# A change to a kernel

A Trainium2 kernel in raw Bass. Each change is traced through the code before it is run; then its result is given, and at the end why.

## The inputs

From the reference program:

~~~python
D_MODEL = 2048
BATCH = 1
SEQ = 256
DEPTH = 1
GRID_W = 64
CTX_LEN = 256
HEAD_DIM = 128
N_Q_HEADS = 16
N_KV_HEADS = 4
Q_PER_KV = N_Q_HEADS // N_KV_HEADS
ATTN_WIDTH = N_Q_HEADS * HEAD_DIM
KV_WIDTH = N_KV_HEADS * HEAD_DIM
N_FOURIER_GROUPS = 4
FOURIER_GROUP_DIM = 256
FOURIER_WIDTH = N_FOURIER_GROUPS * FOURIER_GROUP_DIM
N_BRANCHES = 2
Q_END = ATTN_WIDTH
K_END = Q_END + KV_WIDTH
V_END = K_END + KV_WIDTH
F_END = V_END + FOURIER_WIDTH
IN_WIDTH = F_END + N_BRANCHES * D_MODEL
D_FF = 4 * D_MODEL
N_MOD = 6
Q_BLOCK = 128
ROPE_THETA = 10000.0
ROPE_AXIS_PAIRS = HEAD_DIM // 4
EPS = 1e-6
kernel_name = 'hybrid_gqa_fnet_adaln_prefix_block'
_drawn_inputs = setup_inputs
def setup_inputs(seed: int = 0) -> dict:
    key = jax.random.key(seed)
    ks = jax.random.split(key, 17)
    def nrm(k, shape, scale):
        return jax.random.normal(k, shape, dtype=jnp.float32) * scale
    return {
        'x': nrm(ks[0], (BATCH, SEQ, D_MODEL), 1.0),
        'c': nrm(ks[1], (BATCH, D_MODEL), 1.0),
        'ctx': nrm(ks[2], (BATCH, CTX_LEN, D_MODEL), 1.0),
        'c_ctx': nrm(ks[3], (D_MODEL,), 1.0),
        'w_ada': nrm(ks[4], (DEPTH, D_MODEL, N_MOD * D_MODEL), 0.5 * D_MODEL ** -0.5),
        'b_ada': nrm(ks[5], (DEPTH, N_MOD * D_MODEL), 0.02),
        'norm1_g': 1.0 + nrm(ks[6], (DEPTH, D_MODEL), 0.02),
        'w_in': nrm(ks[7], (DEPTH, D_MODEL, IN_WIDTH), D_MODEL ** -0.5),
        'q_norm_g': 1.0 + nrm(ks[8], (DEPTH, HEAD_DIM), 0.02),
        'k_norm_g': 1.0 + nrm(ks[9], (DEPTH, HEAD_DIM), 0.02),
        'w_attn_o': nrm(ks[10], (DEPTH, ATTN_WIDTH, D_MODEL), ATTN_WIDTH ** -0.5),
        'w_fourier': nrm(ks[11], (DEPTH, FOURIER_WIDTH, D_MODEL), FOURIER_WIDTH ** -0.5),
        'w_out': nrm(ks[12], (DEPTH, D_MODEL, D_MODEL), D_MODEL ** -0.5),
        'norm2_g': 1.0 + nrm(ks[13], (DEPTH, D_MODEL), 0.02),
        'w1': nrm(ks[14], (DEPTH, D_MODEL, D_FF), D_MODEL ** -0.5),
        'w2': nrm(ks[15], (DEPTH, D_FF, D_MODEL), D_FF ** -0.5),
        'final_norm_g': 1.0 + nrm(ks[16], (D_MODEL,), 0.02),
    }
def setup_inputs(seed=0):
    import zlib
    import numpy as np
    out = dict(_drawn_inputs(seed))
    spreads = {}
    factors = {'ctx': 6.324,
     'norm1_g': 8.0,
     'q_norm_g': 8.0,
     'k_norm_g': 8.0,
     'norm2_g': 5.904,
     'final_norm_g': 2.914}
    for name, (base, spread) in spreads.items():
        noise = np.random.default_rng([zlib.crc32(name.encode()), seed]).standard_normal(out[name].shape)
        drawn = base * np.exp(spread * noise) if base else spread * noise
        out[name] = jnp.asarray(drawn.astype(out[name].dtype))
    for name, factor in factors.items():
        out[name] = (out[name] * factor).astype(out[name].dtype)
    return out
~~~

## The kernel

This version passes the check below. Parts that the changes do not touch are left out, as marked.

~~~python
from contextlib import ExitStack
import numpy as np
import concourse.bass as bass
from concourse import mybir
F32 = mybir.dt.float32
F32R = mybir.dt.float32r
ALU = mybir.AluOpType
ACT = mybir.ActivationFunctionType
AX = mybir.AxisListType
P = 128
D = 2048
T = 256
TB = T // P
KT = D // P
HD = 128
NH = 16
NKV = 4
QPK = NH // NKV
DFF = 4 * D
FW = 1024
FG = 256
NC = 1024
HC = 512
EPS = 1e-6
SCALE = HD ** -0.5
K0, V0, FO0, GA0, GF0 = 2048, 2560, 3072, 4096, 6144
RAW = 8
SPL = 4
AHEAD = 2
CHUNKS = [("K", 8), ("V", 8), ("F", 16), ("Q0", 16), ("Q1", 16), ("GA0", 16), ("GA1", 16),
          ("GF0", 16), ("GF1", 16), ("A0", 16), ("B0", 8), ("A1", 16), ("B1", 8), ("O0", 16), ("O1", 16)]
CI = {name: i for i, (name, _) in enumerate(CHUNKS)}
MODS = ["S0", "C0", "S1", "C1"]
MOD_BANKS = {"S0": (0, 1), "C0": (2, 3), "S1": (4, 7), "C1": (4, 7)}
K_AMONG = {("S1", 9): 1, ("S1", 15): 1}
TILES, _k = [], 0
for _name in MODS:
    for _n in range(KT):
        TILES.append((_name, _n))
        for _ in range(K_AMONG.get((_name, _n), 0)):
            TILES.append(("K", _k))
            _k += 1
MODS_END = len(TILES)
for _name, _n in CHUNKS:
    TILES += [(_name, k) for k in range(_k if _name == "K" else 0, _n)]
LAST = {name: m for m, (name, _) in enumerate(TILES)}
FIRST = {name: TILES.index((name, 0)) for name in LAST}
M1 = len(TILES)
N1 = DFF // NC
M2 = M1 + N1 * KT
N2 = DFF // P * (D // NC)
CI1 = len(CHUNKS)
ADA_COLS = [6, 7, 8, 9, 4, 5, 10, 11]
STREAM = []
ADA_AT = {}
ADA_END = {}
_units, _n = 0.0, 0
for _m, (_name, _k) in enumerate(TILES):
    STREAM.append(("M", _m, 0))
    _units += 0.0 if _m < MODS_END + 2 else 2.0 if _name in "KV" else 1.0
    ADA_AT[_m] = []
    while _n < 128 and _n < _units * 0.62:
        ADA_AT[_m].append(_n)
        STREAM.append(("A", _n // KT, _n % KT))
        if _n % KT == KT - 1:
            ADA_END[_m] = _n // KT
        _n += 1
assert _n == 128
S1 = len(STREAM)
STREAM_AT = {("M", m): i for i, (kind, m, _) in enumerate(STREAM) if kind == "M"}
SQX = {8 + 2 * n: n for n in range(4)}
XN = {16 + n: n for n in range(4)}
TAB_K = 21
MOD_COLS = {LAST[name] + (2 if p < 3 else 1): p for p, name in enumerate(MODS)}
XTR = {22 + 2 * n: (("x", "c")[n % 2], n // 2) for n in range(16)}
MODULATE = {}
for _k in range(8):
    MODULATE.setdefault(TILES.index(("K", _k)) - (2 if _k < 4 else 0 if _k == 4 else 1), []).append(_k)
FOUR1 = {FIRST["Q0"] + 1 + d: d for d in range(8)}
FOUR2 = {FIRST["Q0"] + 9 + g: g for g in range(4)}
KTR = {FIRST["V"] + 6 + t: t for t in range(4)}
ROPE_Q = {FIRST[f"Q{c}"] + 17 + g: (c, g) for c in range(2) for g in range(4)}
QTR = {FIRST[f"Q{c}"] + 19 + g: (c, g) for c in range(2) for g in range(4)}
UNITS = NH * TB
SLOT0 = FIRST["Q1"] + 8
SLOTS = {SLOT0 + 2 * u: u for u in range(UNITS + 3)}
OH = {SLOT0 + 2 * UNITS + 1 + g: g for g in range(4)}
OL = {SLOT0 + 2 * (UNITS + 2) + g: g for g in range(4)}
MTR = {FIRST["B0"] + 10 + g: (0, g) for g in range(4)} | {FIRST["O0"] + 1 + g: (1, g) for g in range(4)}
XS_NOW = 3
G1_LOAD, G2_LOAD, X_LOAD = FIRST["Q0"] + 24, FIRST["A0"] + 4, FIRST["A1"] + 20
ADA_SUM = {m + 1: jc for m, jc in ADA_END.items()}
ADA_SUM = {min(m, M1 - 1): jc for m, jc in ADA_SUM.items()}
MISC = [("vec", 0)]
for _m in range(M1):
    if _m in MOD_COLS:
        MISC.append(("mod", MOD_COLS[_m]))
    if _m in XTR:
        MISC.append(XTR[_m])
    if _m in ADA_SUM:
        MISC += [("ada", ADA_SUM[_m], h) for h in range(1 if ADA_SUM[_m] < 4 else 2)]
    if _m in KTR:
        MISC.append(("k", KTR[_m]))
    if _m in FOUR1:
        MISC.append(("four1", FOUR1[_m]))
    if _m in FOUR2:
        MISC.append(("four2", FOUR2[_m]))
    if _m in QTR:
        MISC.append(("q", QTR[_m]))
    if _m in MTR:
        MISC.append(("m", MTR[_m]))
MISC += [("xs", g) for g in range(8)]
MISC_AT, _uses = {}, {4: 0, 5: 0, 6: 0, 7: 0}
_busy_from = next(i for i, k in enumerate(MISC) if k == ("q", (0, 3))) + 1
_busy_to = next(i for i, k in enumerate(MISC) if k == ("m", (0, 0)))
_turn = 0
for _i, _key in enumerate(MISC):
    if _key[0] in ("vec", "mod", "x", "c"):
        _b = (5, 6)[_i % 2]
    elif _busy_from <= _i < _busy_to:
        _b = 5
    else:
        _b = (5, 6, 7)[_turn % 3]
        _turn += 1
    MISC_AT[_key] = (_b, _uses[_b])
    _uses[_b] += 1
HI = [("f", g) for g in range(4)] + [("o", g) for g in range(4)]
HI += [("m", k) for k in MTR.values()] + [("xs", k) for k in range(KT)]
HI_AT = {key: i + 1 for i, key in enumerate(HI)}
def block_program(nc, x, c, ctx_, c_ctx, w_ada, b_ada, norm1_g, w_in, q_norm_g, k_norm_g,
                  w_attn_o, w_fourier, w_out, norm2_g, w1, w2, final_norm_g,
                  identity, dft, rope_c, rope_s, out):
    with ExitStack() as stack:
        base = (nc.sbuf_base + 63) // 64 * 64
# ... lines 135 to 141 left out
        def place(name, shape, dt, region, skip=0):
            return nc.alloc_sbuf_tensor_at(name, shape, dt, offset=where[region] + skip)
        def little(name, shape, dt=F32):
            t = nc.alloc_sbuf_tensor_at(name, shape, dt, offset=small[0])
            n = 4
            for d in shape[1:]:
                n *= d
            small[0] += (n + 31) // 32 * 32
            return t
# ... lines 151 to 157 left out
        hT = [place(f"hT{i}", [P, KT, T], F32R, "h", i * 16384) for i in range(2)]
        cT = [place(f"cT{i}", [P, KT, T], F32R, "c", i * 16384) for i in range(2)]
# ... lines 160 to 167 left out
        xhT = place("xhT", [P, KT, T], F32, "q")
        chT = place("chT", [P, KT, T], F32, "f")
        modrow = place("modrow", [4, NC], F32, "p")
        hmod = place("hmod", [P, 2, 2, T], F32, "p", 4096)
# ... lines 172 to 193 left out
        dft_sb = place("dft_sb", [P, TB, 3 * FG], F32, "g1")
# ... lines 195 to 206 left out
        mods = little("mods", [P, 2, KT, 2])
        gain1 = little("gain1", [P, KT, 2])
# ... lines 209 to 234 left out
        bank = [stack.enter_context(nc.psum_tensor(f"bank{i}", [P, HC], F32)) for i in range(8)]
        def sem(name):
            return stack.enter_context(nc.semaphore(name))
# ... lines 238 to 241 left out
        dft_in = sem("dft_in")
# ... lines 243 to 260 left out
        gain_ready = sem("gain_ready")
        h_hi = sem("h_hi")
        h_tmp = sem("h_tmp")
        h_lo = sem("h_lo")
# ... lines 265 to 299 left out
        def misc_wait_full(eng, key):
            b, n = MISC_AT[key]
            eng.wait_ge(misc_full[b], n + 1)
            return bank[b]
        def misc_wait_freed(eng, key):
            b, n = MISC_AT[key]
            eng.wait_ge(misc_free[b], n + 1)
        def wait_bank(eng, ci, last, b):
            if b < 3:
                eng.wait_ge(bank_full, 3 * ci + b + 1)
            else:
                eng.wait_ge(gemm_done, last + 1)
        @block.sync
        def _(sp):
            def slot_free(s):
                if s < RAW:
                    return
                kind, a, k = STREAM[s - RAW]
                if kind == "M":
                    sp.wait_ge(wl_done, a + 1)
                else:
                    sp.wait_ge(mac_step, a * KT + k + 1)
            def tile_source(m):
# ... lines 323 to 334 left out
                return {"A": w_attn_o, "B": w_fourier, "O": w_out}[name[0]][r, n * NC:(n + 1) * NC]
            for s, (kind, a, k) in enumerate(STREAM):
                if kind == "M" and a == G1_LOAD:
                    b, n = MISC_AT["four2", 3]
# ... lines 339 to 347 left out
                if kind == "M":
                    src = tile_source(a)
                else:
                    src = w_ada[k * P:(k + 1) * P, ADA_COLS[a] * NC:(ADA_COLS[a] + 1) * NC]
                dst = raw[:, s % RAW, :]
                if kind == "M" and TILES[a][0] in "KV":
                    dst = dst.rearrange("p (t n) -> p t n", t=2)
                sp.dma_start(dst, src).then_inc(raw_full[s % RAW], 16)
            def load_w1(i, k):
                s = S1 + k
                if isinstance(i, int) and i == 0 and k < RAW:
                    slot_free(s)
                else:
                    sp.wait_ge(wl_done, i * KT + (M1 + k - RAW + 1))
                sp.dma_start(raw[:, s % RAW, :], w1[k * P:(k + 1) * P, bass.ts(i, NC)])\
                    .then_inc(raw_full[s % RAW], 16)
# ... lines 364 to 368 left out
            with nc.sync.Fori(0, N2 // 8) as g:
                for j in range(8):
                    sp.wait_ge(wl_done, g * 8 + (M2 + j - RAW + 1))
                    sp.dma_start(raw[:, (S1 + j) % RAW, :],
                                 w2[bass.ds(g * 512 + (j // 2) * P, P), (j % 2) * NC:(j % 2 + 1) * NC])\
                        .then_inc(raw_full[(S1 + j) % RAW], 16)
            sp.wait_ge(x1_ready, 8)
            sp.dma_start(fgrow[:], final_norm_g.partition_broadcast(P)).then_inc(fg_in, 16)
            for b in range(TB):
                sp.wait_ge(res_ready, b + 1)
                sp.dma_start(out[b * P:(b + 1) * P, :], res[:, b, :]).then_inc(stored, 16)
            sp.wait_ge(stored, 16 * TB)
        @block.gpsimd
        def _(pool):
            nc.gpsimd.memset(ones[:], 1.0).then_inc(const_set, 1)
            nc.gpsimd.memset(cc4[:, 4 * KT:].bitcast(F32), 0.0).then_inc(const_set, 1)
            nc.gpsimd.memset(half_neg[:], -0.5).then_inc(const_set, 1)
            pool.wait_ge(const_set, 3)
            steps = [0]
            def then(ins):
                steps[0] += 1
                ins.then_inc(pool_step, 1)
                pool.wait_ge(pool_step, steps[0])
            def rstd(result, total, mean, width, n):
                then(nc.gpsimd.tensor_scalar(mean, total, 1.0 / width, EPS, ALU.mult, ALU.add))
                return nc.gpsimd.tensor_tensor(result, mean, half_neg[:, 0:n], ALU.pow)
            pool.wait_ge(sqx_ready, 4)
            rstd(rsx[:], ssx[:], msum[:, 0:4], D, 4).then_inc(rstd_ready, 1)
            pool.wait_ge(sqk_ready, 16)
            pool.wait_ge(rstd_ready, 1)
            rstd(rsk[:], ssk[:], msum[:], HD, 16).then_inc(rstd_ready, 1)
            for ch in range(2):
                pool.wait_ge(sqq_ready, 16 * (ch + 1))
                pool.wait_ge(rstd_ready, 2 + ch)
                then(rstd(rsq[:, ch, :], ssq[:, ch, :], msum[:], HD, 16))
                then(nc.gpsimd.tensor_scalar(qs[:, ch, :], rsq[:, ch, :], SCALE, None, ALU.mult))
                nc.gpsimd.tensor_scalar(nqs[:, ch, :], qs[:, ch, :], -1.0, None, ALU.mult).then_inc(rstd_ready, 1)
            for parts, result, seen, n in ((ss1, rs1, sq1_ready, 4), (ss2, rs2, sq2_ready, 5)):
                pool.wait_ge(seen, 8)
                pool.wait_ge(rstd_ready, n)
                then(nc.gpsimd.tensor_tensor(parts[:, :, 0:2], parts[:, :, 0:2], parts[:, :, 2:4], ALU.add))
                then(nc.gpsimd.tensor_tensor(msum2[:, 0:2], parts[:, :, 0], parts[:, :, 1], ALU.add))
                rstd(result[:], msum2[:, 0:2], msum2[:, 2:4], D, 2).then_inc(rstd_ready, 1)
        @block.scalar
        def _(act):
            act.dma_start(ident[:], identity).then_inc(ident_in, 16)
            for r in (0, 2):
                act.dma_start(pair_sum[r:r + 2, :], identity[0:2, 0:2]).then_inc(ident_in, 16)
            act.dma_start(rows[0:16, :], c.rearrange("(r n) -> r n", n=P)).then_inc(vec_in, 16)
            act.dma_start(rows[16:32, :], c_ctx.rearrange("(r n) -> r n", n=P)).then_inc(vec_in, 16)
            act.dma_start(rows[32:48, :], norm1_g.rearrange("(r n) -> r n", n=P)).then_inc(vec_in, 16)
            act.dma_start(rows[48:64, :], norm2_g.rearrange("(r n) -> r n", n=P)).then_inc(vec_in, 16)
            act.dma_start(rows[64:96, :], b_ada[0:2 * D].rearrange("(r n) -> r n", n=P)).then_inc(vec_in, 16)
            act.dma_start(rows[96:128, :], b_ada[3 * D:5 * D].rearrange("(r n) -> r n", n=P)).then_inc(vec_in, 16)
            act.dma_start(xt[:], x.rearrange("(b p) n -> p b n", p=P)).then_inc(x_in, 16)
            act.dma_start(ct[:], ctx_.rearrange("(b p) n -> p b n", p=P)).then_inc(ctx_in, 16)
            act.dma_start(ropeC[:], rope_c.rearrange("(b p) n -> p b n", p=P)).then_inc(rope_in, 16)
            act.dma_start(ropeS[:], rope_s.rearrange("(b p) n -> p b n", p=P)).then_inc(rope_in, 16)
            act.dma_start(gq[:, 0, :], q_norm_g.partition_broadcast(P)).then_inc(rope_in, 16)
            act.dma_start(gq[:, 1, :], k_norm_g.partition_broadcast(P)).then_inc(rope_in, 16)
            act.dma_start(dft_sb[:], dft.rearrange("(b p) n -> p b n", p=P)).then_inc(dft_in, 16)
            b0 = misc_wait_full(act, ("vec", 0))
            nc.scalar.activation(cols[:], b0[:, 0:P], ACT.Copy).then_inc(misc_free[MISC_AT["vec", 0][0]], 1)
            misc_wait_freed(act, ("vec", 0))
            nc.scalar.activation(th[:], cols[:, 0:2 * KT].rearrange("p (v k) -> p v k", v=2), ACT.Tanh, scale=0.5)\
                .then_inc(tanh_ready, 1)
            act.wait_ge(cc_ready, 1)
            nc.scalar.activation(cc4[:, 0:4 * KT].rearrange("p (k v) -> p k v", v=4)[:, :, 0:2], cc[:], ACT.Copy)\
                .then_inc(cc4_hi, 1)
            def split_hi(m_wait, slot_wait, s, m, n_raw):
                act.wait_ge(raw_full[s % RAW], n_raw)
                if slot_wait is not None:
                    act.wait_ge(gemm_done, slot_wait)
                nc.scalar.activation(wh[:, m % SPL, :], raw[:, s % RAW, :], ACT.Copy).then_inc(wh_done, 1)
            def modulate_hi(k):
                act.wait_ge(gain_ready, 1 if k < 4 else 2)
                for src, dst, vv in ((xhT, hT, 0), (chT, cT, 1)):
                    misc_wait_freed(act, (("x", "c")[vv], k))
                    for f in (2 * k, 2 * k + 1):
                        nc.scalar.activation(dst[0][:, f, :], src[:, f, :], ACT.Identity,
                                             bias=mods[:, 0, f, vv:vv + 1], scale=gain1[:, f, vv:vv + 1])\
                            .then_inc(h_hi, 1)
            def evacuate(name, func, dest, **kw):
                for b in range(4):
                    wait_bank(act, CI[name], LAST[name], b)
                    nc.scalar.activation(dest(b), bank[b][:], func, **kw).then_inc(bank_free, 1)
            def cut(t, col):
                return lambda b: t[:, b % 2, col + b // 2 * HC:col + (b // 2 + 1) * HC]
            def squares(src, junk, total, seen, n):
                for h in range(4):
                    if n + h:
                        act.wait_ge(seen, n + h)
                    nc.scalar.activation(junk(h), src(h), ACT.Square, accum_out=total(h)).then_inc(seen, 1)
            def post(m):
                name, k = TILES[m]
                if m in SQX:
                    n = SQX[m]
                    t, arrived = ((xt, x_in), (ct, ctx_in))[n // 2]
                    act.wait_ge(arrived, 16)
                    if n:
                        act.wait_ge(sqx_ready, n)
                    nc.scalar.activation(junk_x[:], t[:, n % 2, :], ACT.Square, accum_out=ssx[:, n:n + 1])\
                        .then_inc(sqx_ready, 1)
                if name in MODS and k == KT - 1:
                    p = MODS.index(name)
                    act.wait_ge(gemm_done, m + 1)
                    if p:
                        misc_wait_full(act, ("mod", p - 1))
                    for half in range(2):
                        nc.scalar.activation(modrow[:, half * HC:(half + 1) * HC], bank[MOD_BANKS[name][half]][0:4, :],
                                             ACT.Copy).then_inc(modrow_ready, 1)
                if m in XTR:
                    key = XTR[m]
                    b = misc_wait_full(act, key)
                    dst = {"x": xhT, "c": chT}[key[0]]
                    nc.scalar.activation(dst[:, 2 * key[1]:2 * key[1] + 2, :].rearrange("p f t -> p (f t)"), b[:],
                                         ACT.Copy).then_inc(misc_free[MISC_AT[key][0]], 1)
                if m == LAST["K"]:
                    misc_wait_freed(act, ("x", 7))
                    evacuate("K", ACT.Copy, lambda b: kraw[:, b, :])
                if 0 <= m - LAST["K"] - 1 < 4:
                    t = m - LAST["K"] - 1
                    if t == 0:
                        act.wait_ge(bank_free, 4 * CI["K"] + 4)
                        act.wait_ge(const_set, 3)
                    squares(lambda h: kraw[:, t, h * HD:(h + 1) * HD], lambda h: krot[:, t, h * HD:(h + 1) * HD],
                            lambda h: ssk[:, 4 * t + h:4 * t + h + 1],
                            sqk_ready, 4 * t)
                if m == LAST["V"]:
                    misc_wait_freed(act, ("c", 7))
                    evacuate("V", ACT.Copy, lambda b: v[:, b, :])
                if m in KTR:
                    t = KTR[m]
                    b = misc_wait_full(act, ("k", t))
                    nc.scalar.activation(kT[:, :, t * P:(t + 1) * P], b[:].rearrange("p (h t) -> p h t", h=NKV),
                                         ACT.Copy).then_inc(misc_free[MISC_AT["k", t][0]], 1)
# ... lines 505 to 578 left out
                        .then_inc(hi_done, 1)
                for ch in range(2):
                    if m == LAST[f"O{ch}"]:
                        for b in range(4):
                            n = 4 * ch + b
                            act.wait_ge(x1_ready, n + 1)
                            if n:
                                act.wait_ge(sq1_ready, n)
                            nc.scalar.activation(junk_1[:, b, :], cut(x1, ch * NC)(b), ACT.Square,
                                                 accum_out=ss1[:, b % 2, 2 * ch + b // 2:2 * ch + b // 2 + 1])\
                                .then_inc(sq1_ready, 1)
            def modulate2_hi(g):
                b = misc_wait_full(act, ("xs", g))
                for j in range(2):
                    f = 2 * g + j
                    nc.scalar.activation(h2T[0][:, f, :], b[:, j * T:(j + 1) * T], ACT.Identity,
                                         bias=mods2[:, 0, f:f + 1], scale=gain2[:, f:f + 1]).then_inc(hi_done, 1)
            for m, (name, k) in enumerate(TILES):
                for f2 in MODULATE.get(m, []):
                    modulate_hi(f2)
                s = STREAM_AT["M", m]
                split_hi(m, m - SPL + 1 if m >= SPL else None, s, m, 16 * (s // RAW + 1))
                if m >= AHEAD:
                    post(m - AHEAD)
            def hi_1(i, k):
                s = S1 + k
                split_hi(None, i * KT + (M1 + k - SPL + 1), s, k, i * (16 * KT // RAW) + 16 * (s // RAW + 1))
            def hidden(i, g):
                act.wait_ge(hT_full, i * 4 + (g + 1))
                nc.scalar.activation(hid[:, bass.ds(i * 8 + 2 * g, 2), :], bank[4 + g][:].rearrange("p (f t) -> p f t", f=2),
                                     ACT.Square).then_inc(hid_ready, 1)
            for k in range(KT):
                hi_1(0, k)
                if k < AHEAD:
                    post(M1 - AHEAD + k)
                if k == AHEAD - 1:
                    for g in range(XS_NOW):
                        modulate2_hi(g)
                if AHEAD <= k and XS_NOW + k - AHEAD < 8:
                    modulate2_hi(XS_NOW + k - AHEAD)
            with nc.scalar.Fori(1, N1) as i:
# ... lines 620 to 623 left out
            def hi_2(g, j):
                s = S1 + j
                if j % 4 == 0:
                    q = j // 4
                    if not (isinstance(g, int) and g == 0):
                        act.wait_ge(gemm_done, g * 8 + (M2 + j - 4))
                    nc.scalar.activation(hidS[0][:, q, :, :], hid[:, bass.ds(g * 4 + 2 * q, 2), :], ACT.Copy)\
                        .then_inc(hs_hi, 1)
                split_hi(None, g * 8 + (M2 + j - SPL + 1), s, j,
                         g * (16 * 8 // RAW) + 16 * ((s + (M2 - M1)) // RAW + 1))
# ... lines 634 to 649 left out
        def _(dve):
            steps = [0]
            def then(ins):
                steps[0] += 1
                ins.then_inc(dve_step, 1)
                dve.wait_ge(dve_step, steps[0])
            dve.wait_ge(tanh_ready, 1)
            then(nc.vector.tensor_scalar(th[:], th[:], 1.0, 0.5, ALU.add, ALU.mult))
            nc.vector.tensor_tensor(cc[:].rearrange("p k v -> p v k"), th[:],
                                    cols[:, 0:2 * KT].rearrange("p (v k) -> p v k", v=2), ALU.mult).then_inc(cc_ready, 1)
            dve.wait_ge(cc4_hi, 1)
            cc4_k = cc4[:, 0:4 * KT].rearrange("p (k v) -> p k v", v=4)
            nc.vector.tensor_tensor(cc4_k[:, :, 2:4], cc[:], cc4_k[:, :, 0:2].bitcast(F32), ALU.subtract)\
                .then_inc(cc4_ready, 1)
            def rope_tables(which):
                pair = gq[:, which, :].rearrange("p (j two) -> p j two", two=2)
                for t in range(TB):
                    then(nc.vector.tensor_tensor(tabC[:, t, :], ropeC[:, t, :], gq[:, which, :], ALU.mult))
                    s_in = ropeS[:, t, :].rearrange("p (j two) -> p j two", two=2)
                    s_out = tabS[:, t, :].rearrange("p (j two) -> p j two", two=2)
                    for e in range(2):
                        then(nc.vector.tensor_tensor(s_out[:, :, e], s_in[:, :, e], pair[:, :, 1 - e], ALU.mult))
            def mod_columns(p):
                half, kind = divmod(p, 2)
                b = misc_wait_full(dve, ("mod", p))
                f = slice(8 * half, 8 * half + 8)
                bias = cols[:, 64 + 16 * kind + 8 * half:72 + 16 * kind + 8 * half]
                mine = b[:, 0:16].rearrange("p (f v) -> p f v", v=2)
                for vv in range(2):
                    ins = nc.vector.tensor_tensor(mods[:, kind, f, vv], mine[:, :, vv], bias, ALU.add)
                    if vv == 0:
                        then(ins)
                ins.then_inc(misc_free[MISC_AT["mod", p][0]], 1)
                if kind == 1:
                    misc_wait_freed(dve, ("mod", p))
                    for vv in range(2):
                        g = cols[:, 32 + 8 * half:40 + 8 * half]
                        ins = nc.vector.scalar_tensor_tensor(gain1[:, f, vv], mods[:, 1, f, vv], 1.0, g, ALU.add, ALU.mult)
                        if vv == 0:
                            then(ins)
                    ins.then_inc(gain_ready, 1)
            def modulate_lo(k):
                for vv, (src, dst) in enumerate(((xhT, hT), (chT, cT))):
                    n = 2 * k + vv
                    misc_wait_freed(dve, (("x", "c")[vv], k))
                    dve.wait_ge(gain_ready, 1 if k < 4 else 2)
                    if n >= 2:
                        dve.wait_ge(h_lo, n - 1)
                    for j in range(2):
                        f = 2 * k + j
                        nc.vector.tensor_scalar(hmod[:, vv, j, :], src[:, f, :], gain1[:, f, vv:vv + 1],
                                                mods[:, 0, f, vv:vv + 1], ALU.mult, ALU.add).then_inc(h_tmp, 1)
                    dve.wait_ge(h_tmp, 2 * n + 2)
                    dve.wait_ge(h_hi, 2 * n + 2)
                    nc.vector.tensor_tensor(dst[1][:, 2 * k:2 * k + 2, :], hmod[:, vv, :, :],
                                            dst[0][:, 2 * k:2 * k + 2, :].bitcast(F32), ALU.subtract).then_inc(h_lo, 1)
            def split_lo(n_wh, s, m):
                dve.wait_ge(wh_done, n_wh)
                nc.vector.tensor_tensor(wl[:, m % SPL, :], raw[:, s % RAW, :], wh[:, m % SPL, :].bitcast(F32), ALU.subtract)\
                    .then_inc(wl_done, 1)
            def mac(j):
                jc, k = divmod(j, KT)
                s = STREAM.index(("A", jc, k))
                dve.wait_ge(raw_full[s % RAW], 16 * (s // RAW + 1))
                if k == 0:
                    if jc == 0:
                        dve.wait_ge(gemm_done, MODS_END)
                        misc_wait_full(dve, ("mod", 3))
                    if jc >= 2:
                        misc_wait_full(dve, ("ada", jc - 2, 0 if jc < 6 else 1))
                    nc.vector.tensor_scalar(acc[:, jc % 2, :], raw[:, s % RAW, :], cc[:, k, 0:1], None, ALU.mult)\
                        .then_inc(mac_step, 1)
                else:
                    dve.wait_ge(mac_step, j)
                    nc.vector.scalar_tensor_tensor(acc[:, jc % 2, :], raw[:, s % RAW, :], cc[:, k, 0:1], acc[:, jc % 2, :],
                                                   ALU.mult, ALU.add).then_inc(mac_step, 1)
            def rotate(src, dst, t, n):
                c_b = tabC[:, t, :].unsqueeze(1).to_broadcast([P, n, HD])
                s_b = tabS[:, t, :].rearrange("p (j two) -> p j two", two=2)
                s4 = src.rearrange("p (h j two) -> p h j two", h=n, two=2)
                d4 = dst.rearrange("p (h j two) -> p h j two", h=n, two=2)
                for e in range(2):
                    then(nc.vector.tensor_tensor(d4[:, :, :, e], s4[:, :, :, 1 - e],
                                                 s_b[:, :, e].unsqueeze(1).to_broadcast([P, n, HD // 2]), ALU.mult))
                s3 = src.rearrange("p (h d) -> p h d", h=n)
                then(nc.vector.tensor_tensor(s3, s3, c_b, ALU.mult))
                return nc.vector.tensor_tensor(dst, dst, src, ALU.add)
            def cut(t, col):
                return lambda b: t[:, b % 2, col + b // 2 * HC:col + (b // 2 + 1) * HC]
            def post(m):
                if m in XN:
                    n = XN[m]
                    dve.wait_ge(rstd_ready, 1)
                    t = (xt, ct)[n // 2]
                    nc.vector.tensor_scalar(t[:, n % 2, :], t[:, n % 2, :], rsx[:, n:n + 1], None, ALU.mult)\
                        .then_inc(xn_ready, 1)
                if m == TAB_K:
# ... lines 747 to 750 left out
                if m in ADA_SUM:
                    jc = ADA_SUM[m]
                    if jc < 4:
# ... lines 754 to 756 left out
                        nc.vector.tensor_tensor(mods2[:, kind, f], b[:, 0:8],
                                                cols[:, 96 + 16 * kind + 8 * half:104 + 16 * kind + 8 * half], ALU.add)\
                            .then_inc(misc_free[MISC_AT["ada", jc, 0][0]], 1)
                        if kind == 1:
                            misc_wait_freed(dve, ("ada", jc, 0))
                            nc.vector.scalar_tensor_tensor(gain2[:, f], mods2[:, 1, f], 1.0,
                                                           cols[:, 48 + 8 * half:56 + 8 * half], ALU.add, ALU.mult)\
                                .then_inc(g_done, 1)
                    else:
                        row, arrived = ((g1row, g1_in), (g2row, g2_in))[(jc - 4) // 2]
                        dve.wait_ge(arrived, 16)
# ... lines 768 to 773 left out
                if 0 <= t < 4:
# ... lines 775 to 782 left out
                    if t == 3:
                        dve.wait_ge(rstd_ready, 2)
                        for w in range(4):
                            w3 = krot[:, w, :].rearrange("p (h d) -> p h d", h=NKV)
                            nc.vector.tensor_tensor(w3, w3, rsk[:, 4 * w:4 * w + 4].unsqueeze(2).to_broadcast([P, NKV, HD]),
                                                    ALU.mult).then_inc(kn_ready, 1)
                        rope_tables(0)
                if m in FOUR2:
# ... lines 791 to 804 left out
                if m in SLOTS:
# ... lines 806 to 814 left out
                    if 1 <= u < UNITS + 1:
                        w = u - 1
                        dve.wait_ge(exp_done, w + 1)
                        then(nc.vector.reciprocal(rinv[:, w:w + 1], rsum[:, w:w + 1]))
                        nc.vector.tensor_scalar(probs[:, w % 2, :], probs[:, w % 2, :], rinv[:, w:w + 1], None, ALU.mult)\
                            .then_inc(pn_ready, 1)
                if m in OL:
# ... lines 822 to 826 left out
                for ch in range(2):
                    if m == LAST[f"A{ch}"]:
                        dve.wait_ge(bank_free, 4 * CI["GF1"] + 4)
                        for b in range(4):
                            wait_bank(dve, CI[f"A{ch}"], m, b)
                            part = cut(gateA, ch * NC)(b)
                            nc.vector.scalar_tensor_tensor(part, part, 1.0, bank[b][:], ALU.add, ALU.mult)\
                                .then_inc(bank_free, 1)
                    if m == LAST[f"B{ch}"]:
                        for b in range(4):
                            wait_bank(dve, CI[f"B{ch}"], m, b)
                            part = cut(gateF, ch * NC)(b)
                            nc.vector.scalar_tensor_tensor(part, part, 1.0, bank[b][:], ALU.add, ALU.mult)\
                                .then_inc(bank_free, 1)
                        for b in range(4):
                            dve.wait_ge(bank_free, 4 * CI[f"B{ch}"] + b + 1)
                            part = cut(gateA, ch * NC)(b)
                            nc.vector.tensor_tensor(part, part, cut(gateF, ch * NC)(b), ALU.add).then_inc(mid_done, 1)
                    if m == LAST[f"O{ch}"]:
                        dve.wait_ge(xr_in, 16)
                        for b in range(4):
# ... lines 848 to 850 left out
                            if ch:
                                dve.wait_ge(x1_ready, b + 1)
                            nc.vector.tensor_tensor(scr[:, b, :], bank[b][:], g1row[:, col:col + HC], ALU.mult)\
                                .then_inc(bank_free, 1)
                            dve.wait_ge(bank_free, 4 * CI[f"O{ch}"] + b + 1)
                            part = cut(x1, ch * NC)(b)
                            nc.vector.tensor_tensor(part, part, scr[:, b, :], ALU.add).then_inc(x1_ready, 1)
                if m in MTR:
                    ch, g = MTR[m]
                    b = misc_wait_full(dve, ("m", (ch, g)))
                    dve.wait_ge(hi_done, HI_AT["m", (ch, g)])
                    f = 8 * ch + 2 * g
                    nc.vector.scalar_tensor_tensor(mT[1][:, f:f + 2, :].rearrange("p f t -> p (f t)"), b[:], 0.5,
                                                   mT[0][:, f:f + 2, :].rearrange("p f t -> p (f t)").bitcast(F32),
                                                   ALU.mult, ALU.subtract)\
                        .then_inc(misc_free[MISC_AT["m", (ch, g)][0]], 1)
            def modulate2_lo(g):
                b = misc_wait_full(dve, ("xs", g))
                dve.wait_ge(hi_done, HI_AT["xs", 2 * g + 1])
                if g >= 2:
                    misc_wait_freed(dve, ("xs", g - 2))
                for j in range(2):
                    f = 2 * g + j
                    then(nc.vector.tensor_scalar(hmod2[:, g % 2, j, :], b[:, j * T:(j + 1) * T], gain2[:, f:f + 1],
                                                 mods2[:, 0, f:f + 1], ALU.mult, ALU.add))
                nc.vector.tensor_tensor(h2T[1][:, 2 * g:2 * g + 2, :], hmod2[:, g % 2, :, :],
                                        h2T[0][:, 2 * g:2 * g + 2, :].bitcast(F32), ALU.subtract)\
                    .then_inc(misc_free[MISC_AT["xs", g][0]], 1)
            for m, (name, k) in enumerate(TILES):
                for f2 in MODULATE.get(m, []):
                    if f2 == 4:
                        mod_columns(3)
                    modulate_lo(f2)
                split_lo(m + 1, STREAM_AT["M", m], m)
                for j in ADA_AT[m]:
                    mac(j)
                if m >= AHEAD:
                    post(m - AHEAD)
            def lo_1(i, k):
                split_lo(i * KT + (M1 + k + 1), S1 + k, k)
            def relu(i):
                for b in range(4):
                    if b < 3:
                        dve.wait_ge(bank_full, i * 3 + (3 * CI1 + b + 1))
                    else:
                        dve.wait_ge(gemm_done, i * KT + (M1 + KT))
                    if b == 0:
                        if not (isinstance(i, int) and i == 0):
                            dve.wait_ge(hT_full, i * 4)
                    nc.vector.tensor_scalar(hs[:, b % 2, b // 2 * HC:(b // 2 + 1) * HC], bank[b][:], 0.0, None, ALU.max)\
                        .then_inc(bank_free, 1)
            for k in range(KT):
# ... lines 903 to 905 left out
                if k == AHEAD - 1:
                    dve.wait_ge(rstd_ready, 5)
                    for half in range(2):
                        for t in range(TB):
                            nc.vector.tensor_scalar(xs[:, t, half * NC:(half + 1) * NC], x1[:, t, half * NC:(half + 1) * NC],
                                                    rs1[:, t:t + 1], None, ALU.mult).then_inc(xs_ready, 1)
                    dve.wait_ge(g_done, 2)
                    for g in range(XS_NOW):
# ... lines 914 to 921 left out
            def lo_2(g, j):
                if j % 4 == 0:
                    q = j // 4
                    dve.wait_ge(hs_hi, g * 2 + (q + 1))
                    nc.vector.tensor_tensor(hidS[1][:, q, :, :], hid[:, bass.ds(g * 4 + 2 * q, 2), :],
                                            hidS[0][:, q, :, :].bitcast(F32), ALU.subtract).then_inc(hs_lo, 1)
                split_lo(g * 8 + (M2 + j + 1), S1 + j, j)
            for j in range(8):
                lo_2(0, j)
# ... lines 931 to 935 left out
            for b in range(8):
                n, half, t = b // 4, b // 2 % 2, b % 2
                if b % 4 < 3:
                    dve.wait_ge(bank_full, 3 * (CI1 + N1) + 3 * n + b % 4 + 1)
                else:
                    dve.wait_ge(gemm_done, M2 + N2 - 1 + n)
                col = n * NC + half * HC
                then(nc.vector.tensor_tensor(scr2[:, b, :], bank[b][:], g2row[:, col:col + HC], ALU.mult))
                nc.vector.tensor_tensor(x1[:, t, col:col + HC], x1[:, t, col:col + HC], scr2[:, b, :], ALU.add)\
                    .then_inc(x2_ready, 1)
            dve.wait_ge(rstd_ready, 6)
            dve.wait_ge(fg_in, 16)
            for t in range(TB):
                nc.vector.scalar_tensor_tensor(res[:, t, :], x1[:, t, :], rs2[:, t:t + 1], fgrow[:], ALU.mult, ALU.mult)\
                    .then_inc(res_ready, 1)
        @block.tensor
        def _(pe):
            def misc_take(key):
                b, n = MISC_AT[key]
                if n:
                    pe.wait_ge(misc_free[b], n)
                return bank[b], misc_full[b]
            def products(b, terms, start, stop):
                for j, (a_hi, a_lo, w_hi, w_lo) in enumerate(terms):
                    first, last = start and j == 0, stop and j == len(terms) - 1
                    nc.tensor.matmul(bank[b][:], a_hi, w_hi, start=first, stop=False)
                    nc.tensor.matmul(bank[b][:], a_hi, w_lo, start=False, stop=False)
                    ins = nc.tensor.matmul(bank[b][:], a_lo, w_hi, start=False, stop=last)
                return ins
            def tile_products(a, k, slot, banks, start, stop, free=None):
                for n, b in enumerate(banks):
                    half, t = n // 2, n % 2
                    if free is not None:
                        pe.wait_ge(bank_free, free + n)
                    w = slice(half * HC, (half + 1) * HC)
                    cols_t = slice(t * P, (t + 1) * P)
                    ins = products(b, [(a[0][:, k, cols_t], a[1][:, k, cols_t], wh[:, slot, w], wl[:, slot, w])], start, stop)
                    if n == 3:
                        ins.then_inc(gemm_done, 1)
                    elif stop:
                        ins.then_inc(bank_full, 1)
# ... lines 977 to 981 left out
            pe.wait_ge(cc4_ready, 1)
            def token_transposes(key, src, f0):
                b, full = misc_take(key)
                for n in range(4):
                    f, t = f0 + n // 2, n % 2
                    ins = nc.tensor.transpose(b[:, n * P:(n + 1) * P], src[:, t, f * P:(f + 1) * P], ident[:])
                ins.then_inc(full, 1)
            def hook(m):
# ... lines 990 to 1022 left out
                if m in FOUR1:
                    d = FOUR1[m]
                    if d == 0:
                        pe.wait_ge(dft_in, 16)
                    b, full = misc_take(("four1", d))
                    for t in range(TB):
# ... lines 1029 to 1031 left out
                if m in FOUR2:
                    g = FOUR2[m]
                    if g == 0:
                        for d in range(8):
                            misc_wait_freed(pe, ("four1", d))
                    b, full = misc_take(("four2", g))
                    for o in range(2):
# ... lines 1039 to 1053 left out
                if m in SLOTS:
                    u = SLOTS[m]
                    if u == 0:
                        for t in range(4):
                            misc_wait_freed(pe, ("k", t))
                        pe.wait_ge(bank_free, 4 * CI["V"] + 4)
                        for bb in (6, 7):
                            pe.wait_ge(misc_free[bb], max(n + 1 for key, (x_, n) in MISC_AT.items()
                                                          if x_ == bb and MISC.index(key) < _busy_from))
                    if u < UNITS:
                        h, t = divmod(u, TB)
                        if h % 8 == 0 and t == 0:
                            for g in range(4):
                                misc_wait_freed(pe, ("q", (h // 8, g)))
                        if u:
                            pe.wait_ge(exp_done, u)
# ... lines 1070 to 1096 left out
            for m, (name, k) in enumerate(TILES):
                last = m == LAST[name]
                if name == "K":
                    pe.wait_ge(h_lo, 2 * (k + 1))
                pe.wait_ge(wl_done, m + 1)
                if name in MODS:
# ... lines 1103 to 1126 left out
                else:
# ... lines 1128 to 1130 left out
                    if name == "B0" and k == 0:
                        for g in range(4):
                            misc_wait_freed(pe, ("four2", g))
                    if name[0] == "O" and k % 2 == 0 and name == "O0":
                        misc_wait_freed(pe, ("m", divmod(k // 2, 4)))
                    tile_products(a, k, m % SPL, range(4), k == 0, last, 4 * CI[name] - 3 if k == 0 else None)
                hook(m)
            def xs_transposes(g):
                pe.wait_ge(xs_ready, 2 if g < 4 else 4)
                token_transposes(("xs", g), xs, 2 * g)
            for g in range(XS_NOW):
                xs_transposes(g)
            def first_product(i, k):
                pe.wait_ge(wl_done, i * KT + (M1 + k + 1))
                if isinstance(i, int) and i == 0 and k % 2 == 0:
                    misc_wait_freed(pe, ("xs", k // 2))
                tile_products(h2T, k, k % SPL, range(4), k == 0, k == KT - 1,
                              i * 4 + (4 * CI1 - 3) if k == 0 else None)
            def hidden_transposes(i, g):
                if g == 0:
                    pe.wait_ge(bank_free, i * 4 + 4 * (CI1 + 1))
                if isinstance(i, int) and i == 0:
                    if g in (1, 2, 3):
                        pe.wait_ge(misc_free[4 + g], _uses[4 + g])
                else:
                    pe.wait_ge(hid_ready, i * 4 + (g - 3))
                for n in range(4):
                    f, t = 2 * g + n // 2, n % 2
                    ins = nc.tensor.transpose(bank[4 + g][:, n * P:(n + 1) * P], hs[:, t, f * P:(f + 1) * P], ident[:])
                ins.then_inc(hT_full, 1)
# ... lines 1161 to 1175 left out
            def second_product(g, j, start, stop):
                if j % 4 == 0:
                    pe.wait_ge(hs_lo, g * 2 + (j // 4 + 1))
                pe.wait_ge(wl_done, g * 8 + (M2 + j + 1))
                n = j % 2
                if start and j == 0:
                    pe.wait_ge(bank_free, 4 * (CI1 + N1))
                if start and j == 1:
                    pe.wait_ge(hid_ready, 4 * N1)
                q, e = divmod(j // 2, 2)
                tile_products([hidS[0][:, q, :, :], hidS[1][:, q, :, :]], e, j % SPL, range(4 * n, 4 * n + 4),
                              start and j < 2, stop and j >= 6)
# ... lines 1188 to 1211 left out
INPUTS = ["x", "c", "ctx", "c_ctx", "w_ada", "b_ada", "norm1_g", "w_in", "q_norm_g", "k_norm_g", "w_attn_o",
          "w_fourier", "w_out", "norm2_g", "w1", "w2", "final_norm_g"]
def kernel(**inputs):
# ... lines 1215 to 1224 left out
    for name, a in arrays.items():
        args.append(nc.dram_tensor(name, a.shape, mybir.dt.from_np(a.dtype), kind="ExternalInput").ap())
    out = nc.dram_tensor("out_0", (T, D), F32, kind="ExternalOutput").ap()
# ... lines 1228 to 1231 left out
~~~

## The check

Each version is built for the chip and then run in the instruction-level simulator with its race detector on. The run must end, and the outputs must be finite and agree with the reference within bounds. A version can fail by a data race, a semaphore race, a deadlock, NaN or inf, wrong values, a read of memory that it has not written, or a refusal by the build. The simulator fills memory that was never written with NaN and refuses most reads of bytes that still belong to an earlier tile.

## Change 1, to the kernel above

~~~diff
--- before.py
+++ after.py
@@ -32,7 +32,7 @@
 CI = {name: i for i, (name, _) in enumerate(CHUNKS)}
 MODS = ["S0", "C0", "S1", "C1"]
 MOD_BANKS = {"S0": (0, 1), "C0": (2, 3), "S1": (4, 7), "C1": (4, 7)}
-K_AMONG = {("S1", 9): 1, ("S1", 15): 1}
+K_AMONG = {("S1", 6): 1, ("S1", 15): 1, ("C1", 11): 1}
 TILES, _k = [], 0
 for _name in MODS:
     for _n in range(KT):
~~~

### Trace

1. The single hunk rewrites `K_AMONG`: K0 goes after S1 tile 6 instead of 9, K1 stays after S1 tile 15, and K2 is now placed after C1 tile 11. This moves everything derived from `TILES`: `MODS_END`, `LAST["C1"]`, `FIRST["K"]`, `MOD_COLS`, `MODULATE`, the `STREAM`/`ADA_AT` interleave and `MISC`. No shape, buffer size or semaphore name changes.

2. Tile positions, by hand.
   - Before: S1 32..41, K0 42, S1 43..48, K1 49, C1 50..65, K2..K7 66..71, V from 72.
   - After: S0 0..15, C0 16..31, S1 32..38, K0 39, S1 40..48, K1 49, C1 50..61, K2 62, C1 63..66, K3..K7 67..71, V from 72.
   - `LAST["S1"]` stays 48. `LAST["C1"]` goes from 65 to 66 and `MODS_END` from 66 to 67. V and all later tiles keep their numbers.

3. Does the ada stream still fit the `assert _n == 128`? Units start at m = 69, giving 11 K/V tiles at 2.0 (22), plus 192 for the remaining tiles: 214 * 0.62 = 132.7, above 128. The assert holds.

4. `MODULATE` after: K0 at 37, K1 at 47, K2 at 60, K3 at 65, K4 at 68 (`0 if _k == 4`), K5 at 68, K6 at 69, K7 at 70. `MOD_COLS`: 17, 33, 50 and, for p = 3, 66 + 1 = 67.

5. Is K0 too early? `modulate_hi(0)` and `modulate_lo(0)` at 37 wait for `gain_ready` 1. It comes from `mod_columns(1)`. The matching activation copy is `post(31)`, at scalar iteration 33; the column entry is at 33, so a lagged vector post lands at iteration 35. All are before 37. x0 and c0 are transposed at 22 and 24 and freed by scalar iteration 26. PE then takes K0 at 39 under `pe.wait_ge(h_lo, 2 * (k + 1))`, fed at vector iteration 37. That data chain closes. K0 writes banks 0..3, where C0's sums sat in 2 and 3; the gain chain through `modrow` reaches `h_lo`, so their scalar reads precede the write.

6. Is K2 too early? It uses features 4 and 5, in half 0, so `gain_ready` 1 is enough. x2 and c2 are transposed at 30 and 32, and modulation is at 60, before the product at 62. Its operands are ready. Banks 0..3 are separate from C1's (4, 7).

7. Now K4, the first that needs half 1: `act.wait_ge(gain_ready, 1 if k < 4 else 2)`. Scalar iteration 68 runs in this order:
   - `for f2 in MODULATE.get(m, []): modulate_hi(f2)` with f2 = 4, waiting for `gain_ready` ≥ 2;
   - `split_hi(68)`;
   - `post(m - AHEAD)`, that is `post(66)`.

   Which post copies C1's sums out of banks 4 and 7? `if name in MODS and k == KT - 1` is true for C1 tile 15, at m = 66. So the last two `modrow_ready` increments lie in `post(66)`, behind the wait in the same in-order stream. Before the change the tile was 65 and `post(65)` ran in iteration 67, ahead of that wait.

8. Can `gain_ready` reach 2 by another route? Its only printed increment is in `mod_columns` with `kind == 1`: p = 1 gives the first, p = 3 the second. The vector engine calls `mod_columns(3)` at iteration 68 when `f2 == 4`, and its first wait is `misc_wait_full(dve, ("mod", 3))`. That bank is filled by PE from `modrow` after C1. The PE hook body is left out in part, and its exact wait on `modrow_ready` is not visible. The data dependency is visible: `modrow` gets C1's row only from `post(66)`. A hook without that wait would transpose S1's old row while the scalar copy overwrites it; the sound base version needs this order, and `modrow_ready` exists for it.

9. Could the stalled streams still let `post(66)` run? PE needs `wl_done` 68 for tile 67; scalar `split_hi(67)` and vector `split_lo(67)` both run in iteration 67, so PE finishes tile 67 and reaches the mod 3 hook. There it needs the row from scalar. Scalar waits for `gain_ready` 2 from vector, and vector waits for the mod 3 bank from PE. The cycle is scalar → vector → PE → scalar. No timing breaks it, since the ScalarE and VectorE queues are strict FIFO, as the Trainium skill's PSUM page says, and the waits sit in program order.

10. Remaining place: `mac(0)` at vector iteration 69 waits for `gemm_done` ≥ 67 and the mod 3 bank. It lies after iteration 68 and is never reached. The shifted `STREAM` slots are recomputed through `STREAM_AT`, and `slot_free` uses the same list, so they add no earlier fault.

11. Weighing: the early K0 and K2 chains close. The fault is the C1 copy-out, now in iteration 68 behind `modulate_hi(4)`, which depends on it. It is met on every schedule, during the modulation phase. The expected result is a hang with scalar, vector and PE waiting on each other. The residual doubt is the unseen hook's wait.

Verdict before the run: it deadlocks (chance of passing: 3 in 100).

### Result

The version deadlocked.

~~~text
DeadlockException: Deadlock detected!
simulate(): machine quiescent with 9 timeline(s) still parked — deadlock:
  Core 0: ACT waits for DVE, DVE waits for PE, PE waits for ACT.
  The program has branches, so an instruction said to be still to come may never run.
  Core 0: ACT is stuck at I-1554 (EventSemaphore, just before kernel.py:448): gain_ready (Sem130) is 1 and must be >= 2. DVE I-3324 (TensorScalarPtr, kernel.py:687) would add 1, but comes 3 instructions after I-3318, where DVE is stuck.
  Core 0: DVE is stuck at I-3318 (TensorTensor, kernel.py:679): misc_full5 (Sem139) is 10 and must be >= 11. PE I-5646 (Matmult, kernel.py:995) would add 1, but comes 8 instructions after I-5638, where PE is stuck; 24 more instructions would add to it.
  Core 0: PE is stuck at I-5638 (EventSemaphore, just before kernel.py:995): modrow_ready (Sem126) is 6 and must be >= 8. ACT I-1572 (Activation, kernel.py:478) would add 1, but comes 13 instructions after I-1554, where ACT is stuck; 1 more instruction would add to it.
  Core 0: PL is stuck at I-1207 (EventSemaphore, just before kernel.py:393): sqk_ready (Sem147) is 0 and must be >= 16. ACT I-1617 (Activation, kernel.py:461) would add 1, but comes 43 instructions after I-1554, where ACT is stuck; 15 more instructions would add to it.
  Core 0: SP is stuck at I-286 (DMACopy, kernel.py:355): wl_done (Se
~~~

## Trying a fix

Step 7 found this fault, and step 9 closed the cycle: ACT's `gain_ready` 1 of 2, DVE's `misc_full5` 10 of 11 and PE's `modrow_ready` 6 of 8. Modulation of features for K4 and later must follow `post(LAST["C1"])`, so its position needs that floor.

~~~diff
--- before.py
+++ after.py
@@ -76,5 +76,8 @@
 MODULATE = {}
 for _k in range(8):
-    MODULATE.setdefault(TILES.index(("K", _k)) - (2 if _k < 4 else 0 if _k == 4 else 1), []).append(_k)
+    _at = TILES.index(("K", _k)) - (2 if _k < 4 else 0 if _k == 4 else 1)
+    if _k >= 4:
+        _at = max(_at, LAST["C1"] + AHEAD + 1)
+    MODULATE.setdefault(_at, []).append(_k)
 FOUR1 = {FIRST["Q0"] + 1 + d: d for d in range(8)}
 FOUR2 = {FIRST["Q0"] + 9 + g: g for g in range(4)}
~~~

The floor is 66 + 2 + 1 = 69, so K4, K5 and K6 are modulated at 69 and K7 at 70, in order. `post(66)` runs at 68, before the wait. PE passes tile 67 and its hook without K4, and `split_hi(69)` needs only `gemm_done` 66. The new risk is the ada stream, which starts one tile later and shifts misc-bank uses against left-out hooks. Its last sum still falls before tile 271, so passing is likely. Chance of passing: 87 in 100.

The patched version passed the check.

The run confirms that with K4 and K5 modulated at 69 the program ends with outputs in bounds; it does not test the patched version on a chip. The patch cures the fault and keeps all three `K_AMONG` entries. It gives up one iteration of lead for K4 and for K5, while K6 and K7 stay at 69 and 70.

## Why change 1 failed

The rule comes from the code: an in-order stream may not wait for a result of its own later instruction. In the starting kernel C1's last tile was 65, so `post(65)` ran in iteration 67, before the wait.

A chip would hang too (not run): the three waits form a closed cycle whatever the timing, and the Trainium skill's PSUM page calls the ScalarE and VectorE queues strict FIFO.

The trace in hindsight. The forecast before the run was right, and steps 7 and 9 decided it. Step 8 rested on the left-out hook for PE's wait on `modrow_ready` and said so; the message settles it, since PE is stuck on that semaphore. Steps 5 and 6 cleared the early K0 and K2. The failing run got past both, and the patched version, which keeps K0 at 39 and K2 at 62, passed.

To carry over. When extra tiles are inserted into a schedule whose hooks lag by a fixed number of iterations, recompute the iteration of each lagged producer, and check that no wait placed before it in the same engine's stream, in that iteration or an earlier one, depends on it, directly or through other engines.
